# A change to a kernel

A Trainium2 kernel in Tile for eight cores. Each change is traced through the code before it is run; then its result is given, and at the end why.

## The inputs

From the reference program:

~~~python
D_MODEL = 2048
BATCH = 1
SEQ = 256
DEPTH = 1
PLE_DIM = 256
EPS = 1e-6
SSM_EXPAND = 2
D_INNER = SSM_EXPAND * D_MODEL
SSM_HEAD_DIM = 64
SSM_HEADS = D_INNER // SSM_HEAD_DIM
SSM_GROUPS = 8
HEADS_PER_GROUP = SSM_HEADS // SSM_GROUPS
D_STATE = 128
CONV_WIDTH = 4
CHUNK = 128
CONV_DIM = D_INNER + 2 * SSM_GROUPS * D_STATE
D_POOL = D_MODEL
POOL_WINDOWS = (2, 4, 8, 16)
POOL_GROUPS = len(POOL_WINDOWS)
POOL_GROUP_DIM = D_POOL // POOL_GROUPS
D_FF = ((8 * D_MODEL // 3 + 255) // 256) * 256
IN_PROJ_DIM = D_INNER + CONV_DIM + SSM_HEADS + D_POOL + 2 * D_MODEL
kernel_name = "hybrid_ssd_pool_gated_block"
_drawn_inputs = setup_float32
def setup_float32(seed: int = 0) -> dict:
    key = jax.random.key(0)
    ks = jax.random.split(key, 24)
    f32 = jnp.float32
    def nrm(k, shape, scale):
        return jax.random.normal(k, shape, f32) * scale
    def gain(k, shape):
        return 1.0 + 0.1 * jax.random.normal(k, shape, f32)
    dt0 = jnp.exp(jax.random.uniform(ks[5], (DEPTH, SSM_HEADS), f32, math.log(1e-3), math.log(1e-1)))
    dt_bias = dt0 + jnp.log(-jnp.expm1(-dt0))
    a_log = jnp.log(jax.random.uniform(ks[6], (DEPTH, SSM_HEADS), f32, 1.0, 16.0))
    return {
        "x": nrm(ks[0], (BATCH, SEQ, D_MODEL), 1.0),
        "p": nrm(ks[1], (DEPTH, BATCH, SEQ, PLE_DIM), 1.0),
        "w_in": nrm(ks[2], (DEPTH, D_MODEL, IN_PROJ_DIM), D_MODEL ** -0.5),
        "conv_w": nrm(ks[3], (DEPTH, CONV_WIDTH, CONV_DIM), CONV_WIDTH ** -0.5),
        "conv_b": nrm(ks[4], (DEPTH, CONV_DIM), 0.02),
        "dt_bias": dt_bias,
        "a_log": a_log,
        "d_skip": gain(ks[7], (DEPTH, SSM_HEADS)),
        "ssm_norm_g": gain(ks[8], (DEPTH, D_INNER)),
        "w_ssm_out": nrm(ks[9], (DEPTH, D_INNER, D_MODEL), D_INNER ** -0.5),
        "w_pool_grp": nrm(ks[10], (DEPTH, POOL_GROUPS, POOL_GROUP_DIM, POOL_GROUP_DIM), POOL_GROUP_DIM ** -0.5),
        "pool_scale": gain(ks[11], (DEPTH, D_POOL)),
        "w_pool_out": nrm(ks[12], (DEPTH, D_POOL, D_MODEL), D_POOL ** -0.5),
        "w_mix_out": nrm(ks[13], (DEPTH, D_MODEL, D_MODEL), D_MODEL ** -0.5),
        "g_pre_mix": gain(ks[14], (DEPTH, D_MODEL)),
        "g_post_mix": gain(ks[15], (DEPTH, D_MODEL)),
        "g_pre_ffn": gain(ks[16], (DEPTH, D_MODEL)),
        "g_post_ffn": gain(ks[17], (DEPTH, D_MODEL)),
        "w_ffn_in": nrm(ks[18], (DEPTH, D_MODEL, 2 * D_FF), D_MODEL ** -0.5),
        "w_ffn_out": nrm(ks[19], (DEPTH, D_FF, D_MODEL), D_FF ** -0.5),
        "w_ple_proj": nrm(ks[20], (DEPTH, PLE_DIM, D_MODEL), PLE_DIM ** -0.5),
        "w_ple_gate": nrm(ks[21], (DEPTH, D_MODEL, D_MODEL), D_MODEL ** -0.5),
    }
def setup_float32(seed=0):
    import zlib
    import numpy as np
    out = dict(_drawn_inputs(seed))
    spreads = {}
    factors = {'conv_b': 3.431}
    for name, (base, spread) in spreads.items():
        noise = np.random.default_rng([zlib.crc32(name.encode()), seed]).standard_normal(out[name].shape)
        drawn = base * np.exp(spread * noise) if base else spread * noise
        out[name] = __import__('jax').numpy.asarray(drawn.astype(out[name].dtype))
    for name, factor in factors.items():
        out[name] = (out[name] * factor).astype(out[name].dtype)
    return out
def setup_inputs():
    return {k: jnp.asarray(v).astype(jnp.bfloat16) for k, v in setup_float32(0).items()}
~~~

## The kernel

This version passes the check below. Parts that the changes do not touch are left out, as marked.

~~~python
import ml_dtypes
import numpy as np
import concourse.bass as bass
from concourse import mybir
from concourse.kernels.custom_comms.operand import DstId, remote_transfer
from concourse.libnrt import PhysicalAddress, get_dma_mask_from_physical, logical_to_physical_core_id
BF = mybir.dt.bfloat16
F32 = mybir.dt.float32
ALU = mybir.AluOpType
ACT = mybir.ActivationFunctionType
ENG = mybir.EngineType
PAIR_ENGINES = 8
GROUPS = [list(range(8))]
EPS = 1e-6
def input_shard_spec():
    m = ("core_a", "core_b", "hbm")
    return {
        "w_ssm_out": (None, None, m),
        "w_pool_out": (None, None, m),
        "w_mix_out": (None, m, None),
        "w_ffn_out": (None, m, None),
        "w_ple_gate": (None, None, m),
        "w_ple_proj": (None, None, m),
    }
def pool_matrices():
    t = np.arange(256)[None, :]
    s = np.arange(256)[:, None]
    ms = []
    for w in (2, 4, 8, 16):
        m = ((s <= t) & (s > t - w)) / np.minimum(t + 1, w).astype(np.float64)
        m = m - (s == t)
        ms.append(m)
    return np.stack(ms).astype(np.float32).astype(ml_dtypes.bfloat16)
def kernel(tc, ins, outs):
# ... lines 35 to 45 left out
    ):
        rA = act.tile([128, 4096], BF, name="rA")
        rB = act.tile([128, 4096], BF, name="rB")
        rC = act.tile([128, 8192], BF, name="rC")
        W = act.tile([128, 16 * 1408], BF, name="W")
        xt = W[:, 12544:16640].rearrange("p (a n) -> p a n", a=2)
        gpr = act.tile([16, 128], BF, name="gpr")
# ... lines 53 to 59 left out
def body(tc, nc, ins, out, ds, cst, wts, act, tmp, psa, rA, rB, rC, W, xt, gpr, pid, cc):
    V, A, T, G = nc.vector, nc.scalar, nc.tensor, nc.gpsimd
    A.preload_act_table_set("natural_log_exp_and_others")
    sem = iter(cc.sems)
    def xchg(dst_t, src_ap, kind):
        s = next(sem)
        pat = {"ag": dict(repeat="R p f -> S p R f"), "a2a": dict(rearrange="R p S f -> S p R f")}[kind]
        inc = cc.remote_dma_broadcast_einops(dst_t, src_ap, remote_sem=s, **pat)
        cc.wait_inc(s, inc, acquire=[dst_t])
# ... lines 69 to 85 left out
    def mmtile(shape, dt=F32, name="mm"):
        return psa.tile(shape, dt, name=name, tag="mm", bufs=4)
    def sptile(shape, dt=F32, name="sp"):
        return psa.tile(shape, dt, name=name, tag="sp", bufs=2)
    def cptile(shape, dt=F32, name="cp"):
        return psa.tile(shape, dt, name=name, tag="cp", bufs=2)
    def k1(shape, dt, name):
        return tmp.tile(shape, dt, name=name, tag="k1", bufs=7)
    def k2(shape, dt, name):
        return tmp.tile(shape, dt, name=name, tag="k2", bufs=7)
    def k4(shape, dt, name):
        return tmp.tile(shape, dt, name=name, tag="k4", bufs=3)
    def region(t, i, n):
        return t[:, i * 8 * n:(i + 1) * 8 * n].rearrange("p (r f) -> p r f", r=8)
# ... lines 100 to 105 left out
    idf = cst.tile([128, 128], F32, name="idf")
    idb = cst.tile([128, 128], BF, name="idb")
    oneb = cst.tile([128, 128], BF, name="oneb")
    onef = cst.tile([128, 128], F32, name="onef")
    msk = cst.tile([128, 3, 128], BF, name="msk")
    sel = cst.tile([72, 8, 128], BF, name="sel")
    epst = cst.tile([128, 1], F32, name="epst")
# ... lines 113 to 120 left out
    prm = act.tile([14, 128], BF, name="prm")
    prn = act.tile([54, 128], BF, name="prn")
    hp = act.tile([128, 3, 8], BF, name="hp")
# ... lines 124 to 127 left out
    def prow(r0, n, src):
        G.dma_start(out=prn[r0:r0 + n, :], in_=src)
# ... lines 130 to 133 left out
    spl = act.tile([72, 256], BF, name="spl")
    V.memset(spl[:], 0.0)
    one8 = act.tile([8, 256], F32, name="one8")
# ... lines 137 to 140 left out
    def load_in(name, base, width, tag=None):
        t = wts.tile([128, 16, width], BF, name=name, tag=tag or name)
        step = min(width, 256)
        for i in range(0, width, step):
            sync.dma_start(out=t[:, :, i:i + step], in_=w_in[:, :, ds(pid * width + (base + i), step)])
        return t
    par = pid % 2
    bc0 = par * 1024 + (pid // 2) * 256
    w_bc = wts.tile([128, 16, 256], BF, name="w_bc")
    def load_bc(k):
        sync.dma_start(out=w_bc[:, 4 * k:4 * k + 4], in_=w_in[:, 4 * k:4 * k + 4, ds(bc0 + 8192, 256)])
# ... lines 152 to 157 left out
    w_u = wts.tile([128, 16, 264], BF, name="w_u")
    sync.dma_start(out=w_u[:, :, 256:264], in_=w_in[:, :, ds(pid * 8 + 10240, 8)])
    cwx = act.tile([4, 512], BF, name="cwx")
    w_x = wts.tile([128, 16, 512], BF, name="w_x")
# ... lines 162 to 175 left out
    m_sb = cst.tile([128, 2, 256], BF, name="m_sb")
# ... lines 177 to 181 left out
    SYNC = mybir.DependencyInfo(mybir.DependencyClass.Sync, mybir.DependencyReason.DATA)
    def pace_after(ld, name):
        tc.add_manual_dep(ld.ins, name, SYNC, reason="pace")
    def paced(dst, src, room=3.2):
        ld = sync.dma_start(out=dst, in_=src)
        us = 2 * dst.size() / 330e3
        left = room - us
        for nm, u in reversed(chain):
            if left < u:
                pace_after(ld, nm)
                break
            left -= u
        chain.append((ld.ins.name, us))
        return ld
    def paced_in(dst, col, width):
        for k in range(0, 16, 4):
            paced(dst[:, k:k + 4], w_in[:, k:k + 4, ds(col, width)])
    w_f = W[:].rearrange("p (c n) -> p c n", c=16)
    fv = ins["w_ffn_in"][0].rearrange("(c p) n -> p c n", p=128)
    def load_f(cuts, after=None):
        for lo, hi in zip(cuts, cuts[1:]):
            ks = slice(lo, hi)
            ld = paced(w_f[:, ks, 0:704], fv[:, ks, ds(pid * 704, 704)])
            if after:
                pace_after(ld, after)
            paced(w_f[:, ks, 768:1408], fv[:, ks, ds(pid * 704 + 5632, 640)])
    def load_tails():
        for lo, hi in ((0, 8), (8, 16)):
            paced(w_f[:, lo:hi, 704:768], fv[:, lo:hi, ds(pid * 704 + 5632 + 640, 64)])
    fo = ins["w_ffn_out"][0]
    w_o1 = wts.tile([128, 4, 2048], BF, name="w_o1", tag="w_z")
    w_o2 = wts.tile([128, 2, 2048], BF, name="w_o2", tag="w_gs")
    w_pg = wts.tile([128, 16, 256], BF, name="w_pg", tag="w_gp")
    def load_fo(after):
        for i in range(1, 4):
            ld = paced(w_o1[:, i], fo[128 * i:128 * i + 128, :])
            if i == 1:
                pace_after(ld, after)
        paced(w_o2[:, 0], fo[512:640, :])
        paced(w_o2[0:64, 1], fo[640:704, :])
        V.memset(w_o2[64:128, 1], 0.0)
    def load_pg():
        pgv = ins["w_ple_gate"][0].rearrange("(c p) n -> p c n", p=128)
        for i in range(2):
            paced(w_pg[:, 8 * i:8 * i + 8], pgv[:, 8 * i:8 * i + 8])
    parts = ((0, 0, 8), (0, 8, 8), (1, 0, 10), (1, 10, 6))
    def rsq(dst, src, scale, lname):
        l = tmp.tile(list(dst.shape), F32, name=lname)
        A.activation(l[:], src, ACT.Ln, scale=scale, bias=epst[:])
        A.activation(dst, l[:], ACT.Exp, scale=-0.5)
    def sigmoid(e, src):
        A.activation(e, src, ACT.Exp, scale=-1.0)
        A.activation(e, e, ACT.Ln, bias=1.0)
        A.activation(e, e, ACT.Exp, scale=-1.0)
    def mul(dst, a, b):
        V.tensor_tensor(dst, a, b, ALU.mult)
    wm = sptile([128, 128], name="wm")
    def keep_warm(n, w):
        for i in range(n):
            T.matmul(w[:], lhsT=oneb[:], rhs=oneb[:], start=True, stop=True)
    keep_warm(23, wm)
    g_pre = act.tile([128, 16], F32, name="g_pre")
    ss = act.tile([128, 2], F32, name="ss")
    sst = act.tile([128, 2], F32, name="sst")
    rx = act.tile([128, 2], F32, name="rx")
# ... lines 247 to 249 left out
    raw = W[:, 0:4096].rearrange("p (c t) -> p c t", c=16)
    gx = W[:, 8448:12544].rearrange("p (c t) -> p c t", c=16)
    tps = [[mmtile([128, 4, 128], BF, name="tp0") for _ in range(4)]]
    def x_t(a, ks):
        for k in ks:
            T.transpose(tps[a][k // 4][:, k % 4], xt[:, a, k * 128:(k + 1) * 128], idb[:])
    def x_e(a, g4, eng):
        tk = slice(128 * a, 128 * a + 128)
        cs = slice(4 * g4, 4 * g4 + 4)
        if eng:
            V.tensor_tensor(raw[:, cs, tk], tps[a][g4][:], g_pre[:, cs].unsqueeze(2).to_broadcast([128, 4, 128]),
                            ALU.mult)
        else:
            for c in range(4):
                k = 4 * g4 + c
                A.activation(raw[:, k, tk], tps[a][g4][:, c], ACT.Copy, scale=g_pre[:, k:k + 1])
    def x_r(a):
        rsq(rx[:, a:a + 1], sst[:, a:a + 1], 1.0 / 2048, f"lx{a}")
    def x_dg(a):
        V.tensor_scalar(dgr[:, a], idf[:], rx[:, a:a + 1], None, op0=ALU.mult)
    def x_bc(a):
        rps = sptile([128, 128], name="rps")
        T.matmul(rps[:], lhsT=onef[:], rhs=dgr[:, a], start=True, stop=True)
        A.copy(rbc[:, 128 * a:128 * a + 128], rps[:])
    def x_g(a, e, lo, hi):
        tk = slice(128 * a, 128 * a + 128)
        e.tensor_tensor(gx[:, lo:hi, tk], raw[:, lo:hi, tk],
                        rbc[:, tk].unsqueeze(1).to_broadcast([128, hi - lo, 128]), ALU.mult)
    gps_ = cptile([128, 16], BF, name="gpps")
    T.transpose(gps_[:], gpr[:], idb[0:16, 0:16])
    x_t(0, range(8))
    x_t(0, range(8, 16))
# ... lines 282 to 288 left out
    x_r(0)
    def proj(ps, w, c0, toks=None, ks=range(16)):
        for k in ks:
            if toks is None:
                T.matmul(ps, lhsT=w[:, k, c0:c0 + 128], rhs=gx[:, k], start=k == 0, stop=k == 15)
            else:
                tk = slice(128 * toks, 128 * toks + 128)
                T.matmul(ps[:, tk], lhsT=w[:, k, c0:c0 + 128], rhs=gx[:, k, tk], start=k == 0, stop=k == 15)
    cv = act.tile([128, 4, 256], BF, name="cv")
    cvb = act.tile([128, 2, 256], BF, name="cvb")
    accs = {}
    def conv_w(i, q, k):
        return pc[:, 8 * i + 4 * q + k:8 * i + 4 * q + k + 1]
    def conv_id(i, ps, qs=(0, 1)):
        if i not in accs:
            accs[i] = k2([128, 2, 256], F32, "acc")
        for q in qs:
            A.activation(accs[i][:, q], ps, ACT.Identity, scale=conv_w(i, q, 3),
                         bias=pc[:, 24 + 2 * i + q:25 + 2 * i + q])
    def conv_taps(i, ps, qs):
        for s in (1, 2, 3):
            for q, p_ in zip(qs, ps):
                V.scalar_tensor_tensor(accs[i][:, q, s:256], p_[:, 0:256 - s], conv_w(i, q, 3 - s),
                                       accs[i][:, q, s:256], op0=ALU.mult, op1=ALU.add)
    def conv_silu(i):
        e = k2([128, 2, 256], F32, "ce")
        A.activation(e[:], accs[i][:], ACT.Tanh)
        V.scalar_tensor_tensor(cv[:, 2 * i:2 * i + 2] if i < 2 else cvb[:], e[:], 1.0, accs[i][:],
                               op0=ALU.add, op1=ALU.mult)
    pb = mmtile([128, 2, 256], name="pb")
    ups = [mmtile([128, 264], name="ups") for _ in range(2)]
    ut = k1([128, 2, 256], BF, "ut")
    def u_proj(a, ks):
        for k in ks:
            T.matmul(ups[a][:], lhsT=raw[:, k, a * 128:(a + 1) * 128], rhs=w_u[:, k], start=k == 0, stop=k == 15)
    def pb_mm(a, ks):
        tk = slice(128 * a, 128 * a + 128)
        for k in ks:
            for q in range(2):
                T.matmul(pb[:, q, tk], lhsT=w_bc[:, k, 128 * q:128 * q + 128], rhs=raw[:, k, tk],
                         start=k == 0 and q == 0 and a == 0, stop=k == 15, skip_group_check=True)
    pb_mm(0, range(8))
    wm = cptile([128, 128], name="wm")
    tps.append([(sptile if i < 2 else cptile)([128, 4, 128], BF, name="tp1") for i in range(4)])
    x_t(1, range(8))
    keep_warm(4, wm)
# ... lines 335 to 344 left out
    A.activation(junk[:, 0], xt[:, 1, 0:1024], ACT.Square, accum_out=ss[:, 0:1])
    V.scalar_tensor_tensor(junk[:, 1], xt[:, 1, 1024:2048], 1.0, xt[:, 1, 1024:2048], op0=ALU.mult,
                           op1=ALU.mult, accum_out=ss[:, 1:2])
    x_g(0, V, 0, 6)
    V.tensor_reduce(sst[:, 1:2], ss[:], mybir.AxisListType.X, ALU.add)
# ... lines 350 to 361 left out
    def mk_sel(q):
        s_ = sel[32 * q:32 * q + 8]
        G.memset(s_, 1.0)
        G.affine_select(s_, s_, pattern=[[-1, 8], [0, 128]], compare_op=ALU.is_equal, fill=0.0,
                        base=0, channel_multiplier=1)
# ... lines 367 to 371 left out
    dcol = act.tile([128, 4], F32, name="dcol")
    dg = act.tile([128, 4, 128], BF, name="dg")
    G.tensor_copy(dcol[0:64, :], hp[0:64, 2, 0::2])
    G.tensor_copy(dcol[64:128, :], hp[64:128, 2, 1::2])
    for c in range(4):
        G.tensor_scalar(dg[:, c], idb[:], dcol[:, c:c + 1], None, op0=ALU.mult)
    u_proj(1, range(8))
    pps = cptile([128, 30], BF, name="pps")
    T.transpose(pps[:, 16:30], prm[:], idb[0:14, 0:14])
    for c in range(4):
        T.transpose(pps[:, 4 * c:4 * c + 4], cwx[:, c * 128:(c + 1) * 128], idb[0:4, 0:4])
    pc = act.tile([128, 30], F32, name="pc")
    V.tensor_scalar(pc[:], pps[:], 0.5, None, op0=ALU.mult)
    pbn = k2([128, 2, 256], F32, "pbn")
    V.tensor_tensor(pbn[:], pb[:], rbc[:].unsqueeze(1).to_broadcast([128, 2, 256]), ALU.mult)
    for q in range(2):
        conv_id(2, pbn[:, q], (q,))
# ... lines 389 to 391 left out
    ab = act.tile([128, 8], F32, name="ab")
    A.activation(ab[:], hp[:, 1, :], ACT.Exp)
    dv = act.tile([128, 2, 8], F32, name="dv")
    for a in range(2):
        V.scalar_tensor_tensor(dv[:, a], ups[a][:, 256:264], rx[:, a:a + 1], hp[:, 0, :], op0=ALU.mult, op1=ALU.add)
    for a in range(2):
        V.tensor_scalar(ut[:, a], ups[a][:, 0:256], rx[:, a:a + 1], None, op0=ALU.mult)
    da = act.tile([128, 2, 8], F32, name="da")
    A.activation(da[:], dv[:], ACT.Abs)
    A.activation(da[:], da[:], ACT.Exp, scale=-1.0)
    A.activation(da[:], da[:], ACT.Ln, bias=1.0)
    dt = act.tile([128, 2, 8], F32, name="dt")
    V.scalar_tensor_tensor(dt[:], dv[:], 0.0, da[:], op0=ALU.max, op1=ALU.add)
    dta = act.tile([128, 2, 8], F32, name="dta")
    V.scalar_tensor_tensor(dta[:], dt[:], -1.0, ab[:].unsqueeze(1).to_broadcast([128, 2, 8]), op0=ALU.mult,
                           op1=ALU.mult)
    A.preload_act_table_set("exp_and_others")
    px = [mmtile([128, 256], name="pj") for _ in range(2)]
    proj(px[0][:], w_x, 0)
    proj(px[1][:], w_x, 128, ks=range(8))
    plp = sptile([128, 2, 256], name="plp")
    for c in range(2):
        T.matmul(plp[:, c], lhsT=ut[:, 0, c * 128:(c + 1) * 128], rhs=m_sb[:, 0], start=True, stop=False,
# ... lines 415 to 417 left out
    pld = k1([128, 2, 256], BF, "pld")
    A.copy(pld[:], plp[:])
    ppn = cptile([128, 54], BF, name="ppn")
    T.transpose(ppn[:], prn[:], idb[0:54, 0:54])
    pn = act.tile([128, 54], F32, name="pn")
    A.activation(pn[:, 0:4], ppn[:, 0:4], ACT.Copy, scale=0.5)
    A.copy(pn[:, 4:54], ppn[:, 4:54])
    conv_id(0, px[0][:], (0,))
    G_POST, G_FPRE, G_FPOST = (pn[:, 6 + 16 * i:22 + 16 * i] for i in range(3))
    cps = cptile([8, 256], name="cps")
    for a in range(2):
        T.transpose(cps[:, a * 128:(a + 1) * 128], dta[:, a], idf[:])
    conv_taps(2, (pbn[:, 1],), (1,))
    cum = k1([8, 256], F32, "cum")
    V.tensor_tensor_scan(cum[:], one8[:], cps[:], 0.0, ALU.mult, ALU.add)
    c1 = k1([8, 256], F32, "c1")
    c2 = k1([8, 256], F32, "c2")
    hi1 = k1([8, 256], BF, "hi1")
    V.tensor_copy(spl[0:8], cum[:])
    V.tensor_tensor(c1[:], cum[:], spl[0:8], ALU.subtract)
    V.tensor_copy(hi1[:], c1[:])
    A.copy(spl[32:40], c1[:])
    V.tensor_tensor(c2[:], c1[:], hi1[:], ALU.subtract)
    A.copy(spl[64:72], c2[:])
    proj(px[1][:], w_x, 128, ks=range(8, 16))
    nps = cptile([128, 2, 8], name="nps")
    for a in range(2):
        T.transpose(nps[:, a], cum[:, a * 128:(a + 1) * 128], idf[0:8, 0:8])
    ncum = act.tile([128, 2, 8], F32, name="ncum")
    V.tensor_scalar(ncum[:], nps[:], -1.0, None, op0=ALU.mult)
    pcum = act.tile([128, 2, 8], F32, name="pcum")
    V.tensor_copy(pcum[:], nps[:])
    conv_taps(0, (px[0][:],), (0,))
    conv_silu(2)
    pair_ag(bc, cvb, False)
    pair_ag(pl4, pld[:].rearrange("p c t -> p (c t)"), True)
    paced_in(w_x[:, :, 256:512], pid * 512 + 4352, 256)
    w_z = wts.tile([128, 16, 512], BF, name="w_z")
    for i in range(2):
        paced_in(w_z[:, :, 256 * i:256 * i + 256], pid * 512 + 256 * i, 256)
    w_grp = wts.tile([128, 4, 256], BF, name="w_grp")
    paced(
        w_grp[:],
        ins["w_pool_grp"][0].rearrange("g (c p) d -> g p c d", p=128)[ds(pid // 2, 1), :, :, ds(par * 256, 256)]
        .rearrange("g p c d -> (g p) c d"),
    )
    w_gp = wts.tile([128, 16, 256], BF, name="w_gp")
    paced_in(w_gp, pid * 256 + 14400, 256)
    w_pp = wts.tile([128, 2, 256], BF, name="w_pp")
    sync.dma_start(out=w_pp[:], in_=ins["w_ple_proj"][0].rearrange("(c p) n -> p c n", p=128))
    pt = act.tile([128, 2, 256], BF, name="pt")
    sync.dma_start(out=pt[:], in_=ins["p"][0, 0].rearrange("(a p) k -> p a k", p=128))
    xm = rA[0:32, 2048:4096]
    xrows = [(16 * h + t0, tn, 128 * h + 8 * t0) for h, t0, tn in parts]
    w_po = wts.tile([128, 16, 256], BF, name="w_po", tag="w_bc")
    pov = ins["w_pool_out"][0].rearrange("(c p) n -> p c n", p=128)
    for i in range(4):
        paced(w_po[:, 4 * i:4 * i + 4], pov[:, 4 * i:4 * i + 4])
        for r0, n, base in xrows[i:i + 1]:
            sync.dma_start(out=xm[r0:r0 + n, :], in_=x[ds(pid * n + base, n), :])
    w_gs = wts.tile([128, 16, 256], BF, name="w_gs")
    for i in range(4):
        paced(w_gs[:, 4 * i:4 * i + 4], w_in[:, 4 * i:4 * i + 4, ds(pid * 256 + 12352, 256)])
    w_so = wts.tile([128, 32, 256], BF, name="w_so", tag="w_x")
    sov = ins["w_ssm_out"][0].rearrange("(c p) n -> p c n", p=128)
    for i in range(8):
        paced(w_so[:, 4 * i:4 * i + 4], sov[:, 4 * i:4 * i + 4])
    w_mx = wts.tile([128, 2, 2048], BF, name="w_mx", tag="w_u")
    mxv = ins["w_mix_out"][0].rearrange("(c p) n -> p c n", p=128)
    for i in range(4):
        cs = slice(1024 * (i % 2), 1024 * (i % 2) + 1024)
        paced(w_mx[:, i // 2, cs], mxv[:, i // 2, cs])
    load_f(range(3))
    conv_id(0, px[1][:], (1,))
    conv_taps(0, (px[1][:],), (1,))
    dec0 = k4([128, 8, 256], BF, "dec0")
    dec1 = k2([128, 8, 128], BF, "dec1")
    def decay0(hh):
        ps = cptile([128, 2, 256], name="cum0")
        for q in range(2):
            T.matmul(ps[:, q], lhsT=sel[:, 2 * hh + q], rhs=spl[:], start=True, stop=True)
        rl = k1([128, 2, 128], F32, "rl")
        for q in range(2):
            h = 2 * hh + q
            A.activation(rl[:, q], ps[:, q, 0:128], ACT.Relu, scale=-1.0, bias=pcum[:, 0, h:h + 1])
        for q in range(2):
            h = 2 * hh + q
            A.activation(dec0[:, h, 128:256], ps[:, q, 128:256], ACT.Exp, bias=ncum[:, 0, h:h + 1])
        A.activation(dec0[:, 2 * hh:2 * hh + 2, 0:128], rl[:], ACT.Exp, scale=-1.0)
    def decay1(hh):
        ps = cptile([128, 4, 128], name="cum1")
        for q in range(4):
            T.matmul(ps[:, q], lhsT=sel[:, 4 * hh + q], rhs=spl[:, 128:256], start=True, stop=True)
        rl = k2([128, 4, 128], F32, "rl1")
        for q in range(4):
            h = 4 * hh + q
            A.activation(rl[:, q], ps[:, q], ACT.Relu, scale=-1.0, bias=pcum[:, 1, h:h + 1])
        A.activation(dec1[:, 4 * hh:4 * hh + 4], rl[:], ACT.Exp, scale=-1.0)
    px += [mmtile([128, 256], name="pj") for _ in range(2)]
    proj(px[2][:], w_x, 256)
    decay0(0)
    conv_id(1, px[2][:], (0,))
    proj(px[3][:], w_x, 384)
    conv_silu(0)
    conv_id(1, px[3][:], (1,))
# ... lines 523 to 525 left out
    def zsilu(i, ps):
        e = k2([128, 2, 256], F32, "ze")
        A.activation(e[:], ps[:], ACT.Tanh, scale=0.5)
        V.scalar_tensor_tensor(sz[:, 2 * i:2 * i + 2], e[:], 1.0, ps[:], op0=ALU.add, op1=ALU.mult)
    pz = [mmtile([128, 2, 256], name="pj")]
    proj(pz[0][:, 0], w_z, 0)
    decay0(2)
    cbp = sptile([128, 384], name="cbp")
    T.matmul(cbp[:, 0:256], lhsT=bc[:, 0, 0:128], rhs=bc[:, 1], start=True, stop=True)
    T.matmul(cbp[:, 256:384], lhsT=bc[:, 0, 128:256], rhs=bc[:, 1, 128:256], start=True, stop=True)
    cbs = k1([128, 384], BF, "cbs")
    V.tensor_tensor(cbs[:], cbp[:], msk[:].rearrange("p a t -> p (a t)"), ALU.mult)
    conv_silu(1)
    proj(pz[0][:, 1], w_z, 128)
    decay0(3)
    V.tensor_tensor(dec0[:], dec0[:], cbs[:, 0:256].unsqueeze(1).to_broadcast([128, 8, 256]), ALU.mult)
    psrc = k1([128, 2, 256], BF, "psrc")
    pmx = sptile([128, 2, 256], name="pmx")
    for d in range(2):
        for c in range(4):
            T.matmul(pmx[:, d], lhsT=w_grp[:, c, d * 128:(d + 1) * 128],
                     rhs=pl4[:, c // 2, 256 * (c % 2):256 * (c % 2) + 256], start=c == 0, stop=c == 3)
    for d in range(2):
        A.activation(psrc[:, d], pmx[:, d], ACT.Copy, scale=pn[:, 4 + d:5 + d])
    xchg(pall, psrc[:].rearrange("p d t -> p (d t)"), "ag")
    xtp = sptile([128, 2, 512], BF, name="xtp")
    for a in range(2):
        for c in range(4):
            T.transpose(xtp[:, a, c * 128:(c + 1) * 128], cv[:, c, a * 128:(a + 1) * 128], idb[:])
    xdt = k2([128, 2, 8, 64], BF, "xdt")
    V.tensor_tensor(
        xdt[:].rearrange("p a h q -> p (a h) q"), xtp[:].rearrange("p a (h q) -> p (a h) q", q=64),
        dt[:].rearrange("p a h -> p (a h)").unsqueeze(2).to_broadcast([128, 16, 64]), ALU.mult)
    decay1(0)
    pz.append(mmtile([128, 2, 256], name="pj"))
    proj(pz[1][:, 0], w_z, 256)
    decay1(1)
    V.tensor_tensor(dec1[:], dec1[:], cbs[:, 256:384].unsqueeze(1).to_broadcast([128, 8, 128]), ALU.mult)
    zsilu(0, pz[0])
    proj(pz[1][:, 1], w_z, 384)
    zsilu(1, pz[1])
    A.preload_act_table_set("natural_log_exp_and_others")
    yps = []
    for a in range(2):
        tk = slice(128 * a, 128 * a + 128)
        ps = sptile([128, 4, 128], name="yps")
        yps.append(ps)
        for c in range(4):
            T.matmul(ps[:, c], lhsT=dg[:, c], rhs=cv[:, c, tk], start=c == 0, stop=False, skip_group_check=True)
        for c in range(4):
            for hh in range(2):
                h = 2 * c + hh
                pr = slice(64 * hh, 64 * hh + 64)
                T.matmul(ps[pr, c], lhsT=xdt[:, 0, h], rhs=dec0[:, h, tk], start=False, stop=a == 0,
                         skip_group_check=True)
                if a == 1:
                    T.matmul(ps[pr, c], lhsT=xdt[:, 1, h], rhs=dec1[:, h], start=False, stop=True,
                             skip_group_check=True)
    y2, ysq = [], []
    for a in range(2):
        t = k2([128, 4, 128], F32, "y2")
        mul(t[:], yps[a][:], sz[:, :, 128 * a:128 * a + 128])
        y2.append(t)
        q = k1([128, 4, 128], BF, "ysq")
        A.activation(q[:], t[:], ACT.Square)
        ysq.append(q)
    def ynorm(a):
        ps = cptile([128, 128], name="yss")
        for c in range(4):
            T.matmul(ps[:], lhsT=oneb[:], rhs=ysq[a][:, c], start=c == 0, stop=c == 3)
        ry = k1([128, 128], F32, "ry")
        rsq(ry[:], ps[:], 1.0 / 2048, "ly")
        ysrc = k1([128, 4, 128], BF, "ysrc")
        for c in range(4):
            V.scalar_tensor_tensor(ysrc[:, c], y2[a][:, c], pn[:, c:c + 1], ry[:], op0=ALU.mult, op1=ALU.mult)
        xchg(yall[a], ysrc[:].rearrange("p d t -> p (d t)"), "ag")
    xmp = cptile([128, 16, 32], BF, name="xmp")
    for c in range(16):
        T.transpose(xmp[:, c], xm[:, c * 128:(c + 1) * 128], idb[0:32, 0:32])
    xmt = act.tile([128, 16, 32], F32, name="xmt")
    A.copy(xmt[:], xmp[:])
    def gate(w, e, halves, at={}):
        if len(halves) == 2:
            ps, o = mmtile([128, 2, 256], name="pj"), e[:]
        else:
            ps, o = mmtile([128, 2, 128], name="pj"), e[:, :, 128 * halves[0]:128 * halves[0] + 128]
        for q in range(2):
            if len(halves) == 2:
                for k in range(16):
                    proj(ps[:, q], w, 128 * q, ks=(k,))
                    if (q, k) in at:
                        at[q, k]()
            else:
                tk = slice(128 * halves[0], 128 * halves[0] + 128)
                for k in range(16):
                    T.matmul(ps[:, q], lhsT=w[:, k, 128 * q:128 * q + 128], rhs=gx[:, k, tk],
                             start=k == 0, stop=k == 15)
            if q == 0:
                yield
        sigmoid(o, ps[:])
        yield
    egp = k2([128, 2, 256], F32, "egp")
    egs = k2([128, 2, 256], F32, "egs")
    g1 = gate(w_gp, egp, (0, 1), {(0, 9): lambda: ynorm(0)})
    next(g1)
    next(g1)
    mg = act.tile([128, 2, 256], BF, name="mg")
    def scatter_src(nm, tn=16):
        return k4([128, 8, 16, tn], BF, nm)
    def evac_scatter(dst_, c0, ps, eng, tn=16):
        o = dst_[:].rearrange("p s c t -> p c s t")[:, c0:c0 + 4]
        i = ps[:].rearrange("p c (s t) -> p c s t", t=tn)
        return (A.copy(o, i) if eng == 0 else V.tensor_copy(o, i)).ins.name
    m1s = []
    marks = {}
    def pool_out(h):
        tk = slice(128 * h, 128 * h + 128)
        ps = mmtile([128, 2, 128], name="pop")
        pv = pall.rearrange("p r (d t) -> p r d t", t=256)
        for q in range(2):
            for k in range(16):
                T.matmul(ps[:, q], lhsT=w_po[:, k, q * 128:(q + 1) * 128], rhs=pv[:, k // 2, k % 2, tk],
                         start=k == 0, stop=k == 15)
        m1 = k1([128, 2, 128], F32, "m1")
        mul(m1[:], egp[:, :, tk], ps[:])
        m1s.append(m1)
    def ssm_mix(h, fill, points):
        fill = iter(fill)
        tk = slice(128 * h, 128 * h + 128)
        ya = yall[h].rearrange("p r (c t) -> p (r c) t", t=128)
        m2 = k1([128, 2, 128], F32, "m2")
        for q in range(2):
            ps = mmtile([128, 128], name="sop")
            for k in range(32):
                T.matmul(ps[:], lhsT=w_so[:, k, q * 128:(q + 1) * 128], rhs=ya[:, k], start=k == 0, stop=k == 31)
                if (q, k) in points:
                    next(fill, None)
            mul(m2[:, q], egs[:, q, tk], ps[:])
            for ph, t0, tn in parts:
                if ph == h:
                    sl = slice(8 * t0, 8 * t0 + 8 * tn)
                    V.tensor_tensor(mg[:, q, tk].rearrange("p (s t) -> p s t", t=16)[:, :, t0:t0 + tn],
                                    m2[:, q, sl].rearrange("p (s t) -> p s t", t=tn),
                                    m1s[h][:, q, sl].rearrange("p (s t) -> p s t", t=tn), ALU.add)
        src = scatter_src("ms")
        pms = []
        def mix_mm(c4, k):
            if k == 0:
                pms.append(mmtile([128, 4, 128], name="mxp"))
            for q in range(4):
                n = 4 * c4 + q
                T.matmul(pms[c4][:, q], lhsT=w_mx[:, k, n * 128:(n + 1) * 128], rhs=mg[:, k, tk],
                         start=q == 0 and k == 0, stop=k == 1, skip_group_check=True)
        for c4 in range(3):
            mix_mm(c4, 0)
        for c4 in range(4):
# ... lines 682 to 684 left out
            mark = evac_scatter(src, 4 * c4, pms[c4], c4 % 2)
        marks["mix", h] = mark
        xchg(rm[h], src[:].rearrange("p s c t -> p s (c t)"), "a2a")
    def bt(r, tn):
        return r[:].unsqueeze(1).to_broadcast([128, 16, tn])
    def sumsq(parts_, nm, tn):
        sq = tmp.tile([128, 16, tn], BF, name=nm + "q", tag="sq")
        for cs, a in parts_:
            A.activation(sq[:, cs], a, ACT.Square)
        return sq
    def gain(parts_, g, nm, tn):
        t = k1([128, 16, tn], F32, nm)
        for cs, a in parts_:
            V.tensor_tensor(t[:, cs], a, g[:, cs].unsqueeze(2).to_broadcast([128, cs.stop - cs.start, tn]), ALU.mult)
        return t
    def rms(sq, nm, tn):
        ps = cptile([128, tn], name=nm + "s")
        if len(sq.shape) == 2:
            T.matmul(ps[:], lhsT=onef[:], rhs=sq[:], start=True, stop=True)
        else:
            for c in range(16):
                T.matmul(ps[:], lhsT=oneb[:], rhs=sq[:, c], start=c == 0, stop=c == 15)
        r = tmp.tile([128, tn], F32, name="rs", tag="rs")
        rsq(r[:], ps[:], 1.0 / 2048, "ls")
        return r
    def chunk_sum(sq, nm, tn):
        c = tmp.tile([128, tn], F32, name=nm + "c", tag="cs")
        V.tensor_reduce(c[:], sq[:].rearrange("p c t -> p t c"), mybir.AxisListType.X, ALU.add)
        return c
    def partials(recv, nm, tn, cpe):
        res = []
        if cpe:
            ps = sptile([128, cpe, tn], name=nm + "p")
            for r in range(8):
                T.matmul(ps[:].rearrange("p c t -> p (c t)"), lhsT=idb[:], rhs=recv[:, r, 0:cpe * tn], start=r == 0,
                         stop=r == 7)
            res.append((slice(0, cpe), ps[:]))
        if cpe < 16:
            acc = k1([128, 16 - cpe, tn], F32, nm + "d")
            V.tensor_reduce(acc[:].rearrange("p c t -> p (c t)"),
                            recv[:, :, cpe * tn:16 * tn].rearrange("p r f -> p f r"), mybir.AxisListType.X, ALU.add)
            res.append((slice(cpe, 16), acc[:]))
        return res
    x1 = []
    def mix_in(h):
        ps = partials(rm[h], f"mx{h}", 16, (8, 0)[h])
        sq = sumsq(ps, f"mx{h}", 16)
        t = gain(ps, G_POST, "mxt", 16)
        yield
        r1 = rms(sq, f"mx{h}", 16)
        V.tensor_tensor(t[:], t[:], bt(r1, 16), ALU.mult)
        o = act.tile([128, 16, 16], F32, name=f"x1{h}")
        V.tensor_tensor(o[:], t[:], xmt[:, :, 16 * h:16 * h + 16], ALU.add)
        x1.append(o)
        sq = sumsq([(slice(0, 16), o[:])], f"fq{h}", 16)
        yield
        t2 = gain([(slice(0, 16), o[:])], G_FPRE, "hg", 16)
        r2 = rms(sq, f"fq{h}", 16)
        hs = tmp.tile([128, 16, 16], BF, name="hs", tag="hs")
        i = V.tensor_tensor(hs[:], t2[:], bt(r2, 16), ALU.mult)
        marks[h] = i.ins.name
        xchg(ha[h], hs[:].rearrange("p c t -> p (c t)"), "ag")
        yield
    pool_out(0)
    next(g := gate(w_gs, egs, (0,)))
    next(g)
    g = gate(w_gs, egs, (1,))
    def fill0():
        ynorm(1)
        yield
        yield from g
    fill = fill0()
    ssm_mix(0, fill, {(0, 10), (1, 31)})
    next(fill)
    load_f(range(2, 7), marks["mix", 0])
    load_f(range(9, 14))
    pool_out(1)
    ptp = cptile([128, 2, 256], BF, name="ptp")
    for c in range(2):
        for a in range(2):
            T.transpose(ptp[:, c, a * 128:(a + 1) * 128], pt[:, a, c * 128:(c + 1) * 128], idb[:])
    ptt = k1([128, 2, 256], BF, "ptt")
    V.tensor_copy(ptt[:], ptp[:])
    ssm_mix(1, mix_in(0), {(0, 2), (0, 19), (1, 18)})
    load_f(range(6, 9), marks[0])
    load_f(range(8, 10), marks["mix", 1])
    load_f(range(13, 17))
    load_tails()
    ple = act.tile([128, 2, 256], F32, name="ple")
    pep = cptile([128, 2, 256], name="pep")
    for q in range(2):
        for k in range(2):
            T.matmul(pep[:, q], lhsT=w_pp[:, k, q * 128:(q + 1) * 128], rhs=ptt[:, k], start=k == 0, stop=k == 1)
    A.activation(ple[:], pep[:], ACT.Copy, scale=0.5)
    paced(w_o1[:, 0], fo[0:128, :])
    KO = list(range(6)) + list(range(9, 13)) + list(range(6, 9)) + list(range(13, 16))
    hids = [act.tile([128, 6, 128], BF, name=f"hid{h}") for h in range(2)]
    for h in range(2):
        V.memset(hids[h][64:128, 5], 0.0)
    def f_col(m, q):
        c0 = 128 * m if q == 0 else 768 + 128 * m
        return slice(c0, c0 + 128)
    def silu_mul(h, m0, g, u):
        n, c = g.shape[0], g.shape[1]
        e = k1([128, 2, 128], F32, "fe")
        sigmoid(e[0:n, 0:c], g)
        sg = k1([128, 2, 128], F32, "sg")
        mul(sg[0:n, 0:c], e[0:n, 0:c], g)
        mul(hids[h][0:n, m0:m0 + c], sg[0:n, 0:c], u)
    fst = [mmtile([128, 2, 2, 128], name="gup") for _ in range(3)]
    def ffn_in0(fill, points):
        hv = ha[0].rearrange("p r (c t) -> p c r t", t=16)
        for i, k in enumerate(KO):
            for m in range(5):
                for q in range(2):
                    T.matmul(fst[m // 2][:, m % 2, q], lhsT=w_f[:, k, f_col(m, q)], rhs=hv[:, k],
                             start=i == 0 and m % 2 == 0 and q == 0, stop=i == 15, skip_group_check=True)
                if (i, m) in points:
                    next(fill)
        for i, k in enumerate(KO):
            T.matmul(fst[2][:, 1, 0], lhsT=w_f[:, k, f_col(5, 0)], rhs=hv[:, k], start=False, stop=i == 15,
                     skip_group_check=True)
    def ffn_act0(j):
        if j < 2:
            silu_mul(0, 2 * j, fst[j][:, :, 0], fst[j][:, :, 1])
        else:
            silu_mul(0, 4, fst[j][:, 0:1, 0], fst[j][:, 0:1, 1])
            silu_mul(0, 5, fst[j][0:64, 1:2, 0], fst[j][64:128, 1:2, 0])
    def ffn_in1():
        hv = ha[1].rearrange("p r (c t) -> p c r t", t=16)
        ffn_act0(0)
        for m in range(6):
            gps = mmtile([128, 2, 128], name="gup")
            for q in range(2 if m < 5 else 1):
                for k in KO:
                    T.matmul(gps[:, q], lhsT=w_f[:, k, f_col(m, q)], rhs=hv[:, k], start=k == KO[0], stop=k == KO[-1])
            if m < 2:
                ffn_act0(m + 1)
            if m < 5:
                silu_mul(1, m, gps[:, 0:1], gps[:, 1:2])
            else:
                silu_mul(1, m, gps[0:64, 0:1], gps[64:128, 0:1])
    rf, xa, og = [], [], []
# ... lines 828 to 833 left out
    def ffn_out(p, fills={}):
# ... lines 835 to 837 left out
        for c4 in range(4):
            pm = mmtile([128, 4, 8 * tn], name="fop")
            for q in range(4):
                n = 4 * c4 + q
                for k in range(6):
                    w = w_o1[:, k] if k < 4 else w_o2[:, k - 4]
                    rhs = hid[:, k].rearrange("p (r t) -> p r t", t=16)[:, :, t0:t0 + tn]
                    T.matmul(pm[:, q], lhsT=w[:, n * 128:(n + 1) * 128], rhs=rhs, start=k == 0, stop=k == 5)
# ... lines 846 to 849 left out
    def ffn_norm(p):
        h, t0, tn = parts[p]
        ps = partials(rf[p], f"ff{p}", tn, 0 if p < 2 else 16)
        sq = sumsq(ps, f"ff{p}", tn)
        t = gain(ps, G_FPOST, "fft", tn)
# ... lines 855 to 857 left out
        r = rms(sq, f"ff{p}", tn)
        V.tensor_tensor(t[:], t[:], bt(r, tn), ALU.mult)
        o = tmp.tile([128, 16, tn], BF, name="xo", tag="hs")
        marks["xo", p] = V.tensor_tensor(o[:], t[:], x1[h][:, :, t0:t0 + tn], ALU.add).ins.name
        yield
        xchg(xa[p], o[:].rearrange("p c t -> p (c t)"), "ag")
        yield
    pid_v = V.partition_id()
    class Final:
        def __init__(self, p, table):
            self.p, self.table = p, table
            h, t0, self.tn = parts[p]
            self.n = n = 8 * self.tn
            self.base = 128 * h + 8 * t0
            self.xv = xa[p].rearrange("p r (c t) -> p c r t", t=self.tn)
        def mm(self, q):
            if q == 0:
                self.ps = mmtile([128, 2, self.n], name="pgp")
            for k in range(16):
                T.matmul(self.ps[:, q], lhsT=w_pg[:, k, q * 128:(q + 1) * 128], rhs=self.xv[:, k], start=k == 0,
                         stop=k == 15)
        def act(self):
            self.th = k1([128, 2, self.n], F32, "th")
            if self.table:
                A.activation(self.th[:], self.ps[:], ACT.Tanh, scale=0.5)
            else:
                sigmoid(self.th[:], self.ps[:])
        def own(self):
            self.xc = tmp.tile([128, 2, self.n], BF, name="xc", tag="s5", bufs=6)
            V.tensor_copy(self.xc[:].rearrange("p c (r t) -> p c r t", t=self.tn), self.xv[:, ds(pid_v * 2, 2)])
        def vec(self):
            self.ot = tmp.tile([128, 2, self.n], BF, name="ott", tag="s5", bufs=6)
            pe, o = ple[:, :, self.base:self.base + self.n], self.th[:]
            if self.table:
                V.scalar_tensor_tensor(o, o, 1.0, pe, op0=ALU.add, op1=ALU.mult)
            else:
                V.scalar_tensor_tensor(o, o, 2.0, pe, op0=ALU.mult, op1=ALU.mult)
            V.tensor_tensor(self.ot[:], o, self.xc[:], ALU.add)
        def tp(self):
            self.xp = sptile([self.n, 256], BF, name="xp")
            for q in range(2):
                T.transpose(self.xp[:, q * 128:(q + 1) * 128], self.ot[:, q], idb[:])
        def send(self, eng):
            os_ = tmp.tile([self.n, 256], BF, name="os_", tag="s5", bufs=6)
            i = V.tensor_copy(os_[:], self.xp[:]) if eng else A.copy(os_[:], self.xp[:])
            marks["os"] = i.ins.name
            xchg(og[self.p], os_[:], "ag")
    def store(p):
        h, t0, tn = parts[p]
        base = 128 * h + 8 * t0
        ld = (nc.scalar if p == 3 else nc.sync).dma_start(out=out[0, base:base + 8 * tn, :], in_=og[p].rearrange("p r n -> p (r n)"))
        if p == 1:
            pace_after(ld, marks["os"])
    ffn_in0(mix_in(1), ((4, 4), (8, 4), (11, 4)))
    load_fo(marks[1])
    load_pg()
    ffn_in1()
    f = [ffn_norm(p) for p in range(4)]
    e = [Final(0, False), Final(1, False), Final(2, True), Final(3, True)]
    step = [lambda p=p: next(f[p]) for p in range(4)]
    ffn_out(0)
    ffn_out(1, {(2, 2): [step[0]]})
# ... lines 920 to 960 left out
~~~

## The check

Each version is built for the chip and then run in the instruction-level simulator with its race detector on. The run must end, and the outputs must be finite and agree with the reference within bounds. A version can fail by a data race, a semaphore race, a deadlock, NaN or inf, wrong values, a read of memory that it has not written, or a refusal by the build. The simulator fills memory that was never written with NaN and refuses most reads of bytes that still belong to an earlier tile. Tile gives a tile its slot at its first write; tiles of one tag take their slots in the order in which the code first writes them, while other ready work may be reordered; a deadlock over slots is found when the kernel is built. The race detector takes semaphore waits and drains, with what follows from them, as order. Queue order serves between TensorE's matmuls and transposes, except in the row-tile case below; on another engine it does not order a compute instruction's write after an earlier compute instruction's read, whatever the distance. It also counts as data races, when nothing orders them, two engines on one PSUM bank and 32-partition quadrant, reads included; two matmuls from different row tiles of one tiling mode into one bank and quadrant; and two Pool instructions in which different Q7 cores both read or both write the same 16 partitions, the cores being counted from each operand's start partition. A wait on an engine's compute instruction covers its earlier compute instructions. Most reads of SBUF or PSUM bytes last written under another tensor's name are refused, padding included.

## Change 1, to the kernel above

~~~diff
--- before.py
+++ after.py
@@ -464,9 +464,7 @@
     w_gp = wts.tile([128, 16, 256], BF, name="w_gp")
     paced_in(w_gp, pid * 256 + 14400, 256)
     w_pp = wts.tile([128, 2, 256], BF, name="w_pp")
-    sync.dma_start(out=w_pp[:], in_=ins["w_ple_proj"][0].rearrange("(c p) n -> p c n", p=128))
     pt = act.tile([128, 2, 256], BF, name="pt")
-    sync.dma_start(out=pt[:], in_=ins["p"][0, 0].rearrange("(a p) k -> p a k", p=128))
     xm = rA[0:32, 2048:4096]
     xrows = [(16 * h + t0, tn, 128 * h + 8 * t0) for h, t0, tn in parts]
     w_po = wts.tile([128, 16, 256], BF, name="w_po", tag="w_bc")
@@ -480,14 +478,9 @@
         paced(w_gs[:, 4 * i:4 * i + 4], w_in[:, 4 * i:4 * i + 4, ds(pid * 256 + 12352, 256)])
     w_so = wts.tile([128, 32, 256], BF, name="w_so", tag="w_x")
     sov = ins["w_ssm_out"][0].rearrange("(c p) n -> p c n", p=128)
-    for i in range(8):
+    for i in range(6):
         paced(w_so[:, 4 * i:4 * i + 4], sov[:, 4 * i:4 * i + 4])
     w_mx = wts.tile([128, 2, 2048], BF, name="w_mx", tag="w_u")
-    mxv = ins["w_mix_out"][0].rearrange("(c p) n -> p c n", p=128)
-    for i in range(4):
-        cs = slice(1024 * (i % 2), 1024 * (i % 2) + 1024)
-        paced(w_mx[:, i // 2, cs], mxv[:, i // 2, cs])
-    load_f(range(3))
     conv_id(0, px[1][:], (1,))
     conv_taps(0, (px[1][:],), (1,))
     dec0 = k4([128, 8, 256], BF, "dec0")
@@ -581,7 +574,7 @@
                 if a == 1:
                     T.matmul(ps[pr, c], lhsT=xdt[:, 1, h], rhs=dec1[:, h], start=False, stop=True,
                              skip_group_check=True)
-    y2, ysq = [], []
+    y2, ysq, marks = [], [], {}
     for a in range(2):
         t = k2([128, 4, 128], F32, "y2")
         mul(t[:], yps[a][:], sz[:, :, 128 * a:128 * a + 128])
@@ -597,38 +590,38 @@
         rsq(ry[:], ps[:], 1.0 / 2048, "ly")
         ysrc = k1([128, 4, 128], BF, "ysrc")
         for c in range(4):
-            V.scalar_tensor_tensor(ysrc[:, c], y2[a][:, c], pn[:, c:c + 1], ry[:], op0=ALU.mult, op1=ALU.mult)
+            i = V.scalar_tensor_tensor(ysrc[:, c], y2[a][:, c], pn[:, c:c + 1], ry[:], op0=ALU.mult, op1=ALU.mult)
+        marks[f"y{a}"] = i.ins.name
         xchg(yall[a], ysrc[:].rearrange("p d t -> p (d t)"), "ag")
-    xmp = cptile([128, 16, 32], BF, name="xmp")
-    for c in range(16):
-        T.transpose(xmp[:, c], xm[:, c * 128:(c + 1) * 128], idb[0:32, 0:32])
-    xmt = act.tile([128, 16, 32], F32, name="xmt")
-    A.copy(xmt[:], xmp[:])
-    def gate(w, e, halves, at={}):
-        if len(halves) == 2:
-            ps, o = mmtile([128, 2, 256], name="pj"), e[:]
-        else:
-            ps, o = mmtile([128, 2, 128], name="pj"), e[:, :, 128 * halves[0]:128 * halves[0] + 128]
+    def gate(w, e, half, at={}, bank=mmtile):
+        tk = slice(128 * half, 128 * half + 128)
+        ps = bank([128, 2, 128], name="pj")
         for q in range(2):
-            if len(halves) == 2:
-                for k in range(16):
-                    proj(ps[:, q], w, 128 * q, ks=(k,))
-                    if (q, k) in at:
-                        at[q, k]()
-            else:
-                tk = slice(128 * halves[0], 128 * halves[0] + 128)
-                for k in range(16):
-                    T.matmul(ps[:, q], lhsT=w[:, k, 128 * q:128 * q + 128], rhs=gx[:, k, tk],
-                             start=k == 0, stop=k == 15)
+            for k in range(16):
+                T.matmul(ps[:, q], lhsT=w[:, k, 128 * q:128 * q + 128], rhs=gx[:, k, tk],
+                         start=k == 0, stop=k == 15)
+                if (q, k) in at:
+                    at[q, k]()
             if q == 0:
                 yield
-        sigmoid(o, ps[:])
+        sigmoid(e[:, :, tk], ps[:])
         yield
     egp = k2([128, 2, 256], F32, "egp")
     egs = k2([128, 2, 256], F32, "egs")
-    g1 = gate(w_gp, egp, (0, 1), {(0, 9): lambda: ynorm(0)})
+    g1 = gate(w_gp, egp, 0, {(1, 7): lambda: ynorm(0)})
     next(g1)
     next(g1)
+    for i in range(6, 8):
+        ld = paced(w_so[:, 4 * i:4 * i + 4], sov[:, 4 * i:4 * i + 4])
+        if i == 6:
+            pace_after(ld, marks["y0"])
+    mxv = ins["w_mix_out"][0].rearrange("(c p) n -> p c n", p=128)
+    for i in range(4):
+        cs = slice(1024 * (i % 2), 1024 * (i % 2) + 1024)
+        paced(w_mx[:, i // 2, cs], mxv[:, i // 2, cs])
+    sync.dma_start(out=w_pp[:], in_=ins["w_ple_proj"][0].rearrange("(c p) n -> p c n", p=128))
+    sync.dma_start(out=pt[:], in_=ins["p"][0, 0].rearrange("(a p) k -> p a k", p=128))
+    load_f(range(3))
     mg = act.tile([128, 2, 256], BF, name="mg")
     def scatter_src(nm, tn=16):
         return k4([128, 8, 16, tn], BF, nm)
@@ -637,7 +630,6 @@
         i = ps[:].rearrange("p c (s t) -> p c s t", t=tn)
         return (A.copy(o, i) if eng == 0 else V.tensor_copy(o, i)).ins.name
     m1s = []
-    marks = {}
     def pool_out(h):
         tk = slice(128 * h, 128 * h + 128)
         ps = mmtile([128, 2, 128], name="pop")
@@ -746,9 +738,15 @@
         xchg(ha[h], hs[:].rearrange("p c t -> p (c t)"), "ag")
         yield
     pool_out(0)
-    next(g := gate(w_gs, egs, (0,)))
+    next(g := gate(w_gs, egs, 0))
     next(g)
-    g = gate(w_gs, egs, (1,))
+    g = gate(w_gs, egs, 1)
+    next(gp := gate(w_gp, egp, 1, bank=sptile))
+    xmp = cptile([128, 16, 32], BF, name="xmp")
+    for c in range(16):
+        T.transpose(xmp[:, c], xm[:, c * 128:(c + 1) * 128], idb[0:32, 0:32])
+    xmt = act.tile([128, 16, 32], F32, name="xmt")
+    A.copy(xmt[:], xmp[:])
     def fill0():
         ynorm(1)
         yield
@@ -758,6 +756,7 @@
     next(fill)
     load_f(range(2, 7), marks["mix", 0])
     load_f(range(9, 14))
+    next(gp)
     pool_out(1)
     ptp = cptile([128, 2, 256], BF, name="ptp")
     for c in range(2):
~~~

### Trace

1. The diff, in order.
 - Loads of `w_pp` and `pt` leave their place before `xm`. `w_so` stops at 6 of 8 chunks. The `w_mx` loads and `load_f(range(3))` leave.
 - `marks` is created beside `y2, ysq`, and `ynorm` stores `marks["y0"]` and `marks["y1"]`.
 - The `xmp` transposes and `xmt` leave (tag "cp", source `xm` in `rA`).
 - `gate` becomes one half per call, with `at` hooks and a `bank` argument. `g1` covers half 0 of `egp`, with `ynorm(0)` at (1, 7).
 - After `g1` come `w_so` chunks 6 and 7 (chunk 6 paced after `y0`), `w_mx`, `w_pp`, `pt` and `load_f(range(3))`. The later `marks = {}` goes.
 - After the gate on `w_gs`, `gp` (half 1 of `egp`, tag "sp") runs its first part, then `xmp` and `xmt`. `next(gp)` runs again before `pool_out(1)`.

2. Moved loads: does each reader still follow its writer? `w_so` chunks 6 and 7 are `w_so[:, 24:32]`, read at k=24..31 in `ssm_mix(0)`, which is traced after them. `w_mx` is first read in `mix_mm` in `ssm_mix(0)`, also after. `pt` is read by `ptp` after `ssm_mix(0)`, `w_pp` by `pep` after `ssm_mix(1)`. `w_so` gets its slot (tag "w_x") at chunk 0, as earlier, and `w_mx` takes `w_u`'s slot after `u_proj`, which is traced far above. Every byte has its writer under its own name before its reader.

3. `load_f(range(3))`: `zip(cuts, cuts[1:])` gives (0,1) and (1,2), so chunks 0 and 1, `W` columns 0..2815. These overlap `raw` (0..4095), whose readers (`u_proj`, `pb_mm`, `x_g`) precede; moving the load later only adds distance. The next call, `range(2, 7)`, gives chunks 2..5, ending at 6*1408 = 8448, where `gx` begins. `range(9, 14)` begins at 12672, past `gx`'s end at 12544. The second `next(gp)` still reads `gx` after those calls; the spans are disjoint. Chunks 6, 7 and 8, which do overlap `gx`, load after `ssm_mix(1)`, behind gp's matmuls as tracked write-after-read. Nothing overwrites `gx` under `gp`.

4. Can the new pace on `y0` hang the sync queue? `marks["y0"]` is written when hook (1, 7) fires, in the second `next(g1)`; the lookup follows, so the key exists. The DMA of chunk 6 waits for a VectorE instruction. That instruction needs `yss` from `ysq[0]`, hence `xdt`, `dec0`, `sz`, and in queue order the `w_gp` matmuls up to q=1, k=7. Those need `w_x`, `w_z` and `w_gp`, all issued on sync earlier. Nothing held behind chunk 6 (chunk 7, `w_mx`, `w_pp`, `pt`, `w_f`) feeds `ynorm(0)`. No cycle appears. In `paced`, the scan only names older loads in `chain`.

5. `gate` for g1: first trip q=0, k=0 with start; k=15 stop; yield. Then q=1, k=0 with start; at k=7 `ynorm(0)` runs its four matmuls into a "cp" bank; then k=8..15 with start False. Does q=1's start harm q=0? The Trainium skill's PSUM page says the first matmul of a group clears the written-bits of the whole bank, not its data; q=0 has finished accumulating by then, so its 128 columns stay. `ynorm`'s start acts on another bank. The last trip ends in `sigmoid(e[:, :, tk], ps[:])`, both [128,2,128]. Sound.

6. `egp` by halves: `pool_out(0)` reads columns 0..127, written by g1's sigmoid. `pool_out(1)` reads 128..255, written by the second `next(gp)`, the line directly before it. `ssm_mix(0)` reads `m1s[0]`, not `egp`. No unwritten half is read. `gate` on `egs` receives 0 and 1 instead of tuples, and every visible call is converted.

7. Slots of "sp" (2): the order is yps 0, yps 1, gp's `pj`, then `mx0p`. `pj` is 2*128*4 = 1024 bytes, within a bank. It waits for a release by an earlier sp tile; `yps[0]` and `yps[1]` are freed by the two `mul` lines, which do not need `gp`. Could `mx0p` be wanted while `gp` is half done? `mix_in(0)` is first advanced in `ssm_mix(1)`, after the second `next(gp)`. Lines 682 to 684 of `ssm_mix` are left out, but the visible sp uses there are none. On "mm", each full-width g1 tile becomes a half one, and `gp` adds none.

8. Slots of "cp" (2): now yss 0, xmp, yss 1, ptp. `xmp` is freed by `A.copy(xmt[:], xmp[:])`, which waits only on the transposes. k1 order is still ry, ysrc, m1, then ry, ysrc, m2; k2 order still begins y2, y2, egp, egs. No circular wait over slots.

9. `w_gp` now lives until the second `next(gp)`. Its successor `w_pg` (tag "w_gp") is first written in `load_pg`, after `ffn_in0`. The slot is free by then.

10. The late `xm` read: `xm = rA[0:32, 2048:4096]`. Can a peer's transfer land there before the transposes? Lines 100 to 105, which seem to place the receive buffers, are left out. `rm[0]` from a peer needs this core's `yall[0]`, sent in `ynorm(0)`, now before the transposes; `rm[1]` needs `yall[1]`, sent in `ynorm(1)`, which `fill0` runs at (0, 10) of `ssm_mix(0)`, after them. So a landing of `rm[0]` in the upper half of `rA` would race, and one of `rm[1]` would not: TensorE starts and completes matmuls in program order per the Trainium skill's TensorE page, so `yss` for a=1 follows the transposes, and the send, the peer's wait and its return follow. `region(t, i, n)` with n=256 puts index 1 at 2048..4095 and index 0 at 0..2047, but which tensor sits there is not printed. The printed lines show no conflict.

11. `xmt` is first read in `mix_in(0)` after `r1`, past its new write. The transposes stay [32,128] into bf16 with even runs, legal as written.

12. Weighing: the order of loads, halves, slots and pace all close. The riskiest access is the delayed read of `xm`, closed against `rm[1]` by its place before `fill0`'s `ynorm(1)`; the placement of `rm[0]` remains unseen. The forecast is a pass, with a data race on `rA` as the leading alternative.

Verdict before the run: it passes the check (chance of passing: 80 in 100).

### Result

The version passed the check.

## Why change 1 passed

A near version deadlocked:

~~~text
concourse.bass_interp.DeadlockException: Deadlock detected!
Tile mxp_1388 (needed by I-1389, InstMatmult from kernel.py::669) is waiting for a slot of tag 'mm' of pool 'psa' (bufs=4); all of that tag's slots are held by mxp_1378, mxp_1383, pj_1235, pj_1357.
If the tiles on a line above must be live at the same time, raise bufs= for their tag or give some of them another tag.
Core 0, ins I-1390, InstMatmult from kernel.py::669 deadlocked waiting for instruction I-1389, InstMatmult from kernel.py::669 to start in instruction I-1390
Core 0, ins I-1391, InstMatmult from kernel.py::669 deadlocked waiting for instruction I-1389, InstMatmult from kernel.py::669 to start in instruction I-1391
[cut]
~~~

From that version to this one:

~~~diff
--- before.py
+++ after.py
@@ -594,7 +594,7 @@
         marks[f"y{a}"] = i.ins.name
         xchg(yall[a], ysrc[:].rearrange("p d t -> p (d t)"), "ag")
-    def gate(w, e, half, at={}):
+    def gate(w, e, half, at={}, bank=mmtile):
         tk = slice(128 * half, 128 * half + 128)
-        ps = mmtile([128, 2, 128], name="pj")
+        ps = bank([128, 2, 128], name="pj")
         for q in range(2):
             for k in range(16):
@@ -742,5 +742,5 @@
     next(g)
     g = gate(w_gs, egs, 1)
-    next(gp := gate(w_gp, egp, 1))
+    next(gp := gate(w_gp, egp, 1, bank=sptile))
     xmp = cptile([128, 16, 32], BF, name="xmp")
     for c in range(16):
~~~

Decisive is the "mm" tag's four banks during `ssm_mix(0)`. `fill0` starts `g`, the `w_gs` gate on half 1, at point (1, 31); its `pj` is released only by the sigmoid that `next(fill)` runs after `ssm_mix` returns. Meanwhile `for c4 in range(3): mix_mm(c4, 0)` opens three `mxp` tiles before any evacuation. One plus three fills `bufs=4` exactly.

The split keeps a second gate open there. `gp` stops after its q=0 matmuls, and its second `next(gp)` comes only after `ssm_mix(0)`. In the near version `gp` took `mmtile`. The message names the holders: `mxp_1378, mxp_1383, pj_1235, pj_1357`, with `mxp_1388` waiting. The two `pj` are `gp`'s and `g`'s: every other gate has its sigmoid traced earlier, and the twenty numbers between `pj_1357` and `mxp_1378` fit `g`'s sixteen q=0 matmuls, one `mul`, two adds and the `ms` tile. The matmuls that would finish them are traced after `I-1389`, and the message shows `I-1390` and `I-1391` waiting for it to start.

`bank=sptile` moves `gp`'s bank to "sp". Both `yps` tiles are released by the `mul` lines, and the next visible "sp" tile, `mx0p`, is asked for in `ssm_mix(1)`, after `gp` has finished. The rule, that a tile waits for a slot of its tag, is the message's. The old kernel finished both halves of `w_gp` before `ssm_mix(0)`, so one gate was open there.

On a chip. No chip run of this version is shown, and a pass in the simulator leaves that open.

The trace in hindsight. The forecast was right. Step 7 decided it: `gp` sits in "sp", the `mul` lines free both `yps`, `mx0p` comes only in `ssm_mix(1)`, and `gp` adds nothing to "mm". It never formed the count that matters, `g`'s `pj` plus three `mxp` against four, so why that bank was needed went unsaid. 

Step 10 rested on left-out lines for where `rm[0]` lies; the run reported no race on `xm`. Step 7 also leaned on unseen lines of `ssm_mix`; the build found no cycle over slots. The new pace on `y0` of step 4 did not hang.

To carry over. When a change leaves a generator half run across another function, count the PSUM tiles of each tag open at that function's peak, the suspended tile included, and find where the code that releases it stands.
